# A change to a kernel

A Trainium2 kernel in raw Bass. Each change is traced through the code before it is run; then its result is given, and at the end why.

## The inputs

From the reference program:

~~~python
D_MODEL = 1024
BATCH = 1
SEQ = 1024
DEPTH = 1
DEC_BATCH = 8
DEC_SEQ = 4
PAST_LEN = 512
PAGE_SIZE = 128
SSM_WIDTH = D_MODEL // 2
SSM_GROUP = 16
N_SSM_GROUPS = SSM_WIDTH // SSM_GROUP
SSM_STATE = 64
N_HEADS = 8
HEAD_DIM = 64
ATTN_WIDTH = N_HEADS * HEAD_DIM
N_IDX_HEADS = 8
IDX_DIM = 64
TOPK_MAX = 256
Q_BLOCK = 128
N_BUCKETS = 32
MAX_DISTANCE = 128
D_FF = 4 * D_MODEL
EPS = 1e-6
IN_SPLITS = (SSM_WIDTH, ATTN_WIDTH, ATTN_WIDTH, ATTN_WIDTH, N_IDX_HEADS * IDX_DIM, IDX_DIM, N_IDX_HEADS, D_MODEL, D_MODEL)
D_IN = SSM_WIDTH + 3 * ATTN_WIDTH + N_IDX_HEADS * IDX_DIM + IDX_DIM + N_IDX_HEADS + 2 * D_MODEL
kernel_name = 'hybrid_s5_dsa_gated_decode_step'
~~~

The reference program's inputs, by name, type and shape:

~~~text
x_prompt: float32 [1, 1024, 1024]
x_sample: float32 [8, 4, 1024]
cache_k: float32 [1, 40, 128, 8, 64]
cache_v: float32 [1, 40, 128, 8, 64]
cache_kidx: float32 [1, 40, 128, 64]
state_ssm_re: float32 [1, 8, 32, 64]
state_ssm_im: float32 [1, 8, 32, 64]
page_table: int32 [8, 4]
rel_bias: float32 [32, 8]
norm1_g: float32 [1, 1024]
w_in: float32 [1, 1024, 4680]
q_norm_g: float32 [1, 64]
k_norm_g: float32 [1, 64]
ssm_a_re: float32 [1, 32, 64]
ssm_a_im: float32 [1, 32, 64]
ssm_log_dt: float32 [1, 32]
ssm_b_re: float32 [1, 32, 64, 16]
ssm_b_im: float32 [1, 32, 64, 16]
ssm_c_re: float32 [1, 32, 16, 64]
ssm_c_im: float32 [1, 32, 16, 64]
ssm_d: float32 [1, 512]
w_glu: float32 [1, 512, 512]
w_ssm_out: float32 [1, 512, 1024]
w_attn_out: float32 [1, 512, 1024]
w_o: float32 [1, 1024, 1024]
norm2_g: float32 [1, 1024]
w_up: float32 [1, 1024, 4096]
w_down: float32 [1, 4096, 1024]
~~~

## The kernel

This version passes the check below. Parts that the changes do not touch are left out, as marked.

~~~python
import math
from contextlib import ExitStack
import numpy as np
import concourse.bass as bass
from concourse import mybir
P = 128
D = 1024
KD = D // P
SEQ = 1024
NB, NS = 8, 4
T = SEQ + NB * NS
NT = SEQ // P + 1
H, HD = 8, 64
# ... lines 14 to 17 left out
NC = SEQ // L
# ... lines 19 to 26 left out
TOPK, TOPKS = 256, LS // 4
# ... lines 28 to 30 left out
NEG = 1e38
HIDE = 1e30
FIRST = TOPK // P
# ... lines 34 to 66 left out
def hybrid_kernel(nc, a, outs):
# ... lines 68 to 70 left out
    def sem(name):
        return nc.alloc_semaphore(name=name)
# ... lines 73 to 81 left out
    def view(off, *dims):
        n = int(np.prod(dims))
        assert off + n <= WORDS
        views[0] += 1
        skip = off % 8
        x = nc.alloc_sbuf_tensor_at(f"view{views[0]}_at{off}", [P, skip + n], F32,
                                    offset=ARENA_AT + 4 * (off - skip))
        return shaped(x[:, skip:skip + n], dims)
# ... lines 90 to 130 left out
    S = view(31896, 2, GP, SC)
# ... lines 132 to 192 left out
    at = 0
    for i in range(FIRST, NT - 1):
# ... lines 195 to 198 left out
    def keys_of(i):
        return P * (i + 1) if i < NT - 1 else LS
    all_scores = view(SC_AT, SC_WORDS)
    def scores(i):
        return all_scores[0:tw(i), sc_off[i]:sc_off[i] + keys_of(i)]
# ... lines 204 to 215 left out
    R = view(50600, 2, SEQ)
# ... lines 217 to 229 left out
    UNITS = [(i, h) for i in range(FIRST, NT - 1) for h in range(H)]
    PAIRS = len(UNITS) // 2 + 1
    SAMPLE = PAIRS - 2
    V_STEPS = [(n, k) for n in range(1, NT) for k in range(KD)]
    V_OF_PAIR = []
    for pair in range(PAIRS):
# ... lines 236 to 247 left out
    with nc.Block() as block:
# ... lines 249 to 303 left out
        def _(sp):
# ... lines 305 to 377 left out
            for n in range(NT):
                if n == NT - 1:
# ... lines 380 to 383 left out
                    sp.wait_ge(unit_mm, 2 * PAIRS)
# ... lines 385 to 429 left out
        def _(act):
            def square(i):
                act.wait_ge(x_in[i % NX], 16 * (i // NX + 1))
                n = tw(i)
                nc.scalar.activation(psum[0:n, 6:8, :], xt[i % NX][0:n, :].rearrange("p (a b) -> p a b", b=512),
                                     ACT.Square, accum_out=ss[0:n, i:i + 1]).then_inc(sq_done, 1)
# ... lines 436 to 537 left out
            for g in range(NG):
                for half in range(2):
                    nc.scalar.activation(
                        qiS[HD * g:HD * (g + 1)].rearrange("p b (m h) t -> p h m b t", h=2)[:, half, :, BG * g:BG * (g + 1)],
                        qiT[64 * half:64 * half + 64, :, SEQ + NS * BG * g:SEQ + NS * BG * (g + 1)]
# ... lines 543 to 562 left out
            for pair in range(PAIRS):
                for odd in range(2):
# ... lines 565 to 567 left out
                    if pair == SAMPLE:
                        nc.scalar.activation(Rb[odd], row[:, 0:LS], ACT.Relu, scale=HD ** -0.5).then_inc(relu_done, 1)
# ... lines 570 to 573 left out
                    nk_ = keys_of(UNITS[p][0])
                    nc.scalar.activation(R[:, p % 2, 0:nk_], row[:, 0:nk_], ACT.Relu, scale=HD ** -0.5).then_inc(relu_done, 1)
# ... lines 576 to 581 left out
        def _(dve):
# ... lines 583 to 593 left out
            def scale(i):
# ... lines 595 to 610 left out
            scale(0)
            mean(1)
            dve.wait_ge(g1_in, 16)
            for i in range(NT):
                if i + 1 < NT:
                    scale(i + 1)
# ... lines 617 to 763 left out
            for u, (i, h) in enumerate(UNITS):
# ... lines 765 to 767 left out
                nk_ = keys_of(i)
                sc_, r, w = scores(i), R[:, u % 2, 0:nk_], wsc[:, i, h:h + 1]
                if h == 0:
                    if i == 5:
                        dve.wait_ge(kern_st, 32)
                    v.tensor_scalar(sc_[:, 0:nk_ - P], r[:, 0:nk_ - P], w, None, ALU.mult)
                    v.scalar_tensor_tensor(sc_[:, nk_ - P:nk_], r[:, nk_ - P:nk_], w, tri, ALU.mult,
# ... lines 775 to 783 left out
        def _(pe):
# ... lines 785 to 897 left out
                pe.wait_ge(q, 4)
            pe.wait_ge(kern_ev, 8)
            def prompt_units(p):
                i, h = UNITS[p]
                nk_ = keys_of(i)
                u = ring_of(p)
                if u >= 2:
                    pe.wait_ge(relu_done, u - 1)
                for n0 in range(0, nk_, 512):
                    n1 = min(nk_, n0 + 512)
                    for odd in range(2):
                        half = slice(64 * odd, 64 * odd + 64)
                        last = mm(psum[:, 2 * ((u + odd) % 3) + n0 // 512, 0:n1 - n0], qiT[half, h // 2, i * P:(i + 1) * P],
                                  kiT[half, n0:n1], start=True, stop=True)
                        if n1 == nk_:
                            last.then_inc(unit_mm, 1)
            def pages_T(n):
                if n % BG == 0:
                    pe.wait_ge(pg_in[n // BG], 16 * BG * NPG)
                if n >= 1:
                    pe.wait_ge(pT_ev, n)
                for j in range(NPG):
                    last = tr(psum[0:HD, 7, j * P:(j + 1) * P], pg[:, n, j, :], ident)
                last.then_inc(pT_done, 1)
            def sample_units():
                pe.wait_ge(pT_ev, NB)
                pe.wait_ge(qiS_done, 4)
                pe.wait_ge(relu_done, 2 * SAMPLE - 1)
                for g in range(NG):
                    half = slice(HD * g, HD * (g + 1))
                    place = 2 * ((2 * SAMPLE + g) % 3)
                    for s_ in range(BG):
                        mm(psum[HR * s_:HR * (s_ + 1), place, :], qiS[half, BG * g + s_].rearrange("p h t -> p (h t)"),
                           kbT[s_][half, :], start=True, stop=True, tile_position=(HD * g, HR * s_))
                    for s_ in range(BG):
                        at_ = SEQ + NS * (BG * g + s_)
                        last = mm(psum[HR * s_:HR * (s_ + 1), place + 1, 0:NS],
                                  qiS[half, BG * g + s_].rearrange("p h t -> p (h t)"), kiT[half, at_:at_ + NS],
                                  start=True, stop=True, tile_position=(HD * g, HR * s_))
                    last.then_inc(unit_mm, 1)
            def sample_sums():
                pe.wait_ge(sel_done, NB)
                pe.wait_ge(relu_done, 2 * SAMPLE + 2)
                for g in range(NG):
                    for n0, n1 in ((0, PAST), (PAST, LS)):
                        last = mm(psum[0:NB * NS, SUMS + n0 // PAST, 0:n1 - n0], wsel[:, g, :], Rb[g][:, n0:n1],
                                  start=(g == 0), stop=(g == NG - 1))
                last.then_inc(sacc_done, 1)
            for pair in range(PAIRS):
                if pair == SAMPLE:
                    sample_units()
                else:
                    prompt_units(2 * pair if pair < SAMPLE else 2 * pair - 2)
                if pair == PAIRS - 1:
                    sample_sums()
                for n, k in V_OF_PAIR[pair]:
                    project_v(n, k)
                if pair in PAGE_OF_PAIR:
                    pages_T(PAGE_OF_PAIR[pair])
    nc.clear_and_free_semaphores([
        *x_in, par_loaded, g1_in, ident_done, zeroed, sq_done, mean_done, root_done, x_scaled,
        xT_done, sc_done, h_hi_done, h_lo_done, par_T, c_T, c_ev, dt_done, act_par, par_ready, u_mm, u_ev, u_st,
        tabs, kern_mm, kern_ev, kern_st, bt_T, *bt_ev, relb_done, bias_mm, bias_ev, *bias_st, dve_chain,
        pt_in, *pg_in, wi_st, v_mm, v_out, *v_st,
        wcol_in, ki_st, mm_done, ev_done, kw_T, kw_ev, wsc_done, qiS_done, unit_mm, relu_done, acc_done, pT_done, pT_ev,
        sacc_done, sel_done])
    nc.all_engine_barrier()
    st_in = view(45304 + WC, 2, P)
    Uy = view(36568, G, YC)
    M = view(40952, G, P)
    turn = view(36568, 2, GP, NC)
    turn_t = [view(o, GP * (NC // 2)) for o in (40664, 41688)]
    rot = [view(40664 + GP // 2 * NC * n, GP // 2, NC) for n in range(4)]
    vst = view(45304, 2, WC)
    wglu = view(27288, 4, AW)
    sgl = view(29336, 2, TH)
    nrm = view(30360, 3, WC)
    sqb = view(31128, 2, WC)
    gst = view(45048, 2, TH)
# ... lines 977 to 983 stand in the diff
    ysG = (view_r("ys_hi", 6424, 4, T), view_r("ys_lo", 2200, 4, T))
    masks = view(50600, 2 * (SC_WORDS // 4)).bitcast(BF16)
    WIDE = NT - 3
    wide_masks = view(50600 + sc_off[WIDE] // 2, (keys_of(WIDE) + keys_of(WIDE + 1)) // 2)
    NTK = NT - FIRST
    bits = [small(NTK) for _ in range(2)]
    keep_b, thr_b = (x.bitcast(I32) for x in bits)
    thr_f = bits[1]
    cnt = small(NTK)
    kvec = small(NTK)
    need = small(NTK)
    allow = small(NTK)
    allow2 = small(NTK)
    nudge = small(NTK)
    ONE_ULP = 2.0 ** -24 * (1 + 2.0 ** -12)
    ACT_TILES = (3, 6, 7)
    ALONE = 3
    H4 = WC // HD
    msq = small(2, H4)
    tb_in = sem("tb_in")
    def mask_of(i):
        return masks[0:tw(i), sc_off[i]:sc_off[i] + keys_of(i)]
    def counting(i):
        return all_scores[0:tw(i), 0:keys_of(i)] if i >= WIDE else wide_masks[0:tw(i), 0:keys_of(i)]
    def rounds_by_v(n):
        return ALONE + max(0, (n - 1) // 2)
    def rounds_by_gate(j):
        if j < 6:
            return ALONE + 4 + (2 * j) // 3
        if j < 27:
            return SCAN_AT + (j - 6) // 2
        return min(32, SCAN_AT + 10 + (4 * (j - 27)) // 5)
    def skew(h, rows_, cols):
        return bass.AP(tensor=bias_dram.tensor, offset=h * P * 3 * P + P - 1, ap=[[3 * P - 1, rows_], [1, cols]])
    GJ = [(c, m, t3) for c in range(8) for m in range(2) for t3 in range(3)]
    QJ = [(which, c, i) for which in range(2) for c in range(2) for i in range(NT)]
    LJ = [(m, t3) for m in range(4) for t3 in range(3)]
    VA = 3
    S0 = VA
    I0 = S0 + len(VSETS)
    V0 = [n if n < VA else I0 + 1 + n - VA for n in range(NT)]
    G0 = I0 + 1 + NT - VA
    Y0 = G0 + len(GJ)
    Q0 = Y0 + len(VSETS)
    L0 = Q0 + len(QJ)
    BANKS = 6
    SCAN_AT = 11
    def k_stores(n, slot):
        return len([m for m in range(2 * NT, n) if m % 3 == slot])
    with nc.Block() as block:
        mm_done = sem("s3_mm")
        out_done = sem("s3_out")
        m_zero = sem("s3_m_zero")
        m_in = sem("s3_m_in")
        uy_in = sem("s3_uy_in")
        st_loaded = sem("s3_st_loaded")
        pool_chain = sem("s3_pool_chain")
        turned = sem("s3_turned")
        scanned = sem("s3_scanned")
        v_st = [sem("s3_v_st0"), sem("s3_v_st1")]
        g_st = [sem("s3_g_st0"), sem("s3_g_st1")]
        ys_st = [sem("s3_ys_st0"), sem("s3_ys_st1")]
        yt_in = [sem(f"s3_yt_in{m}") for m in range(4)]
        gelu_done = sem("s3_gelu")
        state_T = sem("s3_state_T")
        so_done = sem("s3_so")
        so_st = sem("s3_so_st")
        masked = sem("s3_masked")
        thr_done = sem("s3_thr")
        act_counted = sem("s3_act_counted")
        dve_chain = sem("s3_dve_chain")
        sq_done = sem("s3_sq")
        mean_done = sem("s3_mean")
        root_done = sem("s3_root")
        bank_free = sem("s3_bank_free")
        nrm_done = sem("s3_nrm")
        T_done = sem("s3_T")
        T_ev = sem("s3_T_ev")
        k_st = [sem(f"s3_k_st{q}") for q in range(3)]
# ... lines 1063 to 1066 left out
        def _(sp):
# ... lines 1068 to 1104 left out
            for h in range(H):
                sp.dma_start(Tb[:, h, :], skew(h, P, 2 * P)).then_inc(tb_in, 16)
# ... lines 1107 to 1172 left out
        def _(act):
            counted = [ALONE]
            def count_until(r_end):
                while counted[0] < r_end:
                    act.wait_ge(thr_done, counted[0] + 1)
                    for i in ACT_TILES:
                        j = i - FIRST
                        nc.scalar.activation(mask_of(i), scores(i), ACT.Sign, bias=thr_f[:, j:j + 1], scale=-1.0,
                                             accum_out=cnt[:, j:j + 1]).then_inc(act_counted, 1)
# ... lines 1182 to 1231 left out
            def evac_T(n):
                which, c, i = QJ[n]
                act.wait_ge(T_done, n + 1)
                nc.scalar.activation((qT, kT)[which][:, 2 * c:2 * c + 2, i * P:i * P + tw(i)],
                                     psum[:, 6 + n % 2, 0:2 * P].rearrange("p (m t) -> p m t", t=P)[:, :, 0:tw(i)],
                                     ACT.Copy, scale=1.0 if which else HD ** -0.5).then_inc(T_ev, 1)
            for n, (which, c, i) in enumerate(QJ):
# ... lines 1239 to 1249 left out
                if n in (2 * NT, 2 * NT + 6):
                    for mm_ in range(n // (2 * NT + 6) * 2, n // (2 * NT + 6) * 2 + 2):
                        act.wait_ge(yt_in[mm_], 16)
                        nc.scalar.activation(y2[:, mm_, 0:SEQ].rearrange("p (c t) -> p t c", t=L), Yt[:, mm_, :, 0:NC],
                                             ACT.Gelu_apprx_tanh).then_inc(gelu_done, 1)
                        nc.scalar.activation(y2[:, mm_, SEQ:T].rearrange("p (b t) -> p t b", t=NS), Yt[:, mm_, 0:NS, NC + 1:YC],
# ... lines 1256 to 1358 left out
        def _(dve):
# ... lines 1360 to 1368 left out
            tiles = list(range(FIRST, NT))
# ... lines 1370 to 1372 left out
            for j, i in enumerate(tiles):
                k_ = TOPK if i < NT - 1 else TOPKS
                v.memset(allow[:, j:j + 1], float(keys_of(i) - k_))
                link(v.memset(allow2[:, j:j + 1], float(keys_of(i) - (2 * k_ if i in ACT_TILES else k_))))
            link(v.tensor_copy(allow_p, allow2))
            link(v.tensor_copy(r8_p, r8))
            def count(op, of):
                for j, i in enumerate(tiles):
                    if i in of:
                        ins = v.tensor_scalar(mask_of(i), scores(i), thr_f[0:tw(i), j:j + 1], None, op, ALU.add,
                                              accum_out=cnt[0:tw(i), j:j + 1])
# ... lines 1384 to 1431 left out
                if r < ALONE:
                    link(count(ALU.is_lt, tiles))
                    link(v.tensor_tensor(cnt if r == 0 else keep_b, cnt, allow, ALU.is_le))
                else:
                    link(count(ALU.is_lt, [i for i in tiles if i not in ACT_TILES]))
                    dve.wait_ge(act_counted, len(ACT_TILES) * (r - ALONE + 1))
                    link(v.tensor_tensor(keep_b, cnt, allow_p, ALU.is_le))
                if r == 0:
                    link(v.tensor_scalar(base_p, cnt, -1.0, None, ALU.add))
                else:
                    link(v.scalar_tensor_tensor(base_p, keep_b, bit, base_p, ALU.logical_shift_left, ALU.bitwise_xor))
            link(v.tensor_copy(thr_b, base_p))
            link(count(ALU.is_gt, tiles))
            past = slice(0, NTK - 1)
            link(v.tensor_tensor(nudge[:, past], cnt[:, past], kvec[:, past], ALU.is_ge))
            link(v.scalar_tensor_tensor(need[:, past], thr_f[:, past], -1.0, thr_f[:, past], ALU.mult, ALU.max))
            link(v.tensor_tensor(nudge[:, past], nudge[:, past], need[:, past], ALU.mult))
            link(v.scalar_tensor_tensor(thr_f[:, past], nudge[:, past], ONE_ULP, thr_f[:, past], ALU.mult, ALU.add))
            link(count(ALU.is_gt, ACT_TILES))
            link(v.tensor_tensor(need, kvec, cnt, ALU.subtract))
            for j, i in enumerate(tiles):
                s_, w, m_ = scores(i), tw(i), mask_of(i)
                c = counting(i)
                link(v.tensor_scalar(m_, s_, thr_f[0:w, j:j + 1], None, ALU.is_equal))
                link(v.tensor_tensor_scan(c, m_, m_, 0.0, ALU.add, ALU.max))
                link(v.scalar_tensor_tensor(m_, c, need[0:w, j:j + 1], m_, ALU.is_le, ALU.mult))
                link(v.scalar_tensor_tensor(m_, s_, thr_f[0:w, j:j + 1], m_, ALU.is_le, ALU.subtract))
                if i < NT - 1:
                    link(v.tensor_scalar(m_, m_, -HIDE, None, ALU.mult))
            v.memset(mark, 0.0).then_inc(masked, 1)
            def stat(n):
                r = own(QJ[n][2])
                ms = msq[r, n % 2, :]
                dve.wait_ge(sq_done, n + 1)
                if n >= 2:
                    dve.wait_ge(bank_free, n - 1)
                link(v.tensor_reduce(ms, sqb[r, n % 2, :].rearrange("p (h d) -> p h d", d=HD), AX.X, ALU.add))
                link(v.tensor_scalar(ms, ms, 1.0 / HD, EPS, ALU.mult, ALU.add))
                v.reciprocal(ms, ms).then_inc(mean_done, 1)
            def apply(n):
                which, c, i = QJ[n]
                r = own(i)
                w = tw(i)
                dve.wait_ge(root_done, n + 1)
                if n >= 3:
                    dve.wait_ge(T_done, n - 2)
                    if k_stores(n, n % 3):
                        dve.wait_ge(k_st[n % 3], 16 * k_stores(n, n % 3))
                out = nrm[r, n % 3, :].rearrange("p (h d) -> p h d", d=HD)
                v.tensor_tensor(out, psum[r, (Q0 + n) % BANKS, 0:WC].rearrange("p (h d) -> p h d", d=HD),
                                msq[r, n % 2, :].unsqueeze(2).broadcast_to([w, H4, HD]), ALU.mult).then_inc(bank_free, 1)
                dve.wait_ge(bank_free, n + 1)
                g = (qg, kg)[which]
                v.tensor_tensor(out, out, g[r, :].unsqueeze(1).broadcast_to([w, H4, HD]), ALU.mult).then_inc(nrm_done, 1)
            for n in range(len(QJ)):
                stat(n)
                if n:
                    apply(n - 1)
            apply(len(QJ) - 1)
            dve.wait_ge(gelu_done, 8)
            for j, (m, t3) in enumerate(LJ):
                dve.wait_ge(sig_done, j + 1)
                cols = slice(TH * t3, TH * (t3 + 1))
                v.tensor_tensor(ys_raw[:, m, cols], y2[:, m, cols], sgl[:, j % 2, :], ALU.mult).then_inc(glu_done, 1)
    spent = [tb_in, mm_done, out_done, m_zero, m_in, uy_in, st_loaded, pool_chain, turned, scanned, *v_st, *g_st, *ys_st,
             *yt_in, gelu_done, state_T, so_done, so_st, masked, thr_done, act_counted, dve_chain, sq_done, mean_done,
             root_done, bank_free, nrm_done, T_done, T_ev, *k_st, wglu_in, sig_done, glu_done]
    ya_raw = view(10648, 4, T)
    yaT = (view_r("ya_hi", 14872, 4, T), view_r("ya_lo", 10648, 4, T))
    vsb = view(27544, NT - 1, AW)
    vnew = [view(31640 + AW * b, AW) for b in range(5)]
    Pb = view(34712, 2, SEQ)
    PTs = [view(o + 512 * n, 4, P) for o in (32664, 21144) for n in range(4)]
    inv_b = [view(o, H, HD) for o in (25240, 25752)]
    inv_T = [view(o, 4, P) for o in (26264, 26776)]
    Kp = [view(19096, NPG, AW), view(6424, NPG, AW), view(8472, NPG, AW), qT[:, :, 0:AW], view(27544, NPG, AW),
          view(21144, NPG, AW), view(19096, NPG, AW), qT[:, :, 0:AW]]
    Vp = [view(23192, NPG, AW), view(14872, NPG, AW), view(16920, NPG, AW), view(25240, NPG, AW), view(29592, NPG, AW),
# ... lines 1510 to 1515 stand in the diff
    nmax2 = small(2, 2)
    k_in = [sem(f"k_in{q}") for q in range(NB)]
    v_in = [sem(f"v_in{q}") for q in range(NB)]
    PAIRS = [(i, m) for i in range(NT - 1) for m in range(4)]
    NPAIR = len(PAIRS)
    WIDE_ROWS = 4
    U_WIDE = 4 * WIDE_ROWS
    ON_ACT, ON_DVE = 0, 1
    groups = []
    p_groups = []
    inv_group = {}
    for u, (i, m) in enumerate(PAIRS):
        p_groups.append([])
        for hh in range(2):
            for b0 in range(0, i + 1, 4):
                eng = hh if i < WIDE_ROWS else (ON_ACT if b0 else ON_DVE)
                p_groups[u].append(len(groups))
                groups.append((u, hh, b0, min(4, i + 1 - b0), eng))
        if i and m == (1 if i < WIDE_ROWS else 0):
            inv_group[i - 1] = len(groups)
            groups.append((u, 0, -1, 4, ON_ACT))
    inv_group[NT - 2] = len(groups)
    groups.append((NPAIR, 0, -1, 4, ON_ACT))
    def turn_bank(g):
        return 4 + g % 2 if groups[g][0] < U_WIDE else 6
    def taken(g, eng):
        return len([n for n in range(g + 1) if groups[n][4] == eng])
    def slot(g):
        return len([n for n in range(g) if groups[n][2] >= 0])
    def in_slot(n):
        return [g for g in range(len(groups)) if groups[g][2] >= 0][n]
    def last_of(u, hh):
        return [g for g in p_groups[u] if groups[g][1] == hh][-1]
    def values_bank(i):
        return 6 + i % 2 if i < WIDE_ROWS else 7
    def page_of(sp, b, j):
        return sp.value_load(pt[0:1, b * NPG + j:b * NPG + j + 1], min_val=0, max_val=n_phys - 1)
    def load_page(sp, dst, name, page, done):
        sp.dma_start(dst, a[name].rearrange("l n r h d -> (l n) r (h d)")[bass.ds(page, 1)]
                     .rearrange("n r e -> (n r) e")).then_inc(done, 16)
    def load_new_v(sp, b):
        sp.dma_start(vnew[b % 5][0:NS, :], nv[1][NS * b:NS * (b + 1), :]).then_inc(v_in[b], 16)
    page_ids = {}
    def read_pages(sp, b):
        for j in range(NPG):
            page_ids[b, j] = page_of(sp, b, j)
    def load_keys(sp, b):
        for j in range(NPG):
            load_page(sp, Kp[b][:, j, :], "cache_k", page_ids[b, j], k_in[b])
    def load_values(sp, b):
        for j in range(NPG):
            load_page(sp, Vp[b][:, j, :], "cache_v", page_ids[b, j], v_in[b])
    def row_bank(u, hh):
        if u < U_WIDE:
            return 2 * (u % 2) + hh
        return 2 * ((2 * (u - U_WIDE) + hh) % 3)
    def row_of(u, hh):
        nk_ = keys_of(PAIRS[u][0])
        b0 = row_bank(u, hh)
        return psum[:, b0:b0 + (nk_ + 511) // 512, :].rearrange("p a b -> p (a b)")[:, 0:nk_]
    with nc.Block() as block:
        first_in = sem("s6_first_in")
        rest_in = sem("s6_rest_in")
        pool_done = sem("s6_pool")
        qk_done = sem("s6_qk")
        bias_done = sem("s6_bias")
        max_done = sem("s6_max")
        exp_done = sem("s6_exp")
        pT_done = sem("s6_pT")
        out_of = [sem("s6_out_act"), sem("s6_out_dve")]
        pv_done = sem("s6_pv")
# ... lines 1587 to 1592 stand in the diff
                sp.dma_start(vsb[:, 4 * part:4 * part + 4], nv[0].rearrange("(j p) e -> p j e", p=P)
                             [:, 4 * part:4 * part + 4]).then_inc(done, 16)
            for b in range(4):
                for h in range(H):
                    r0 = H * NS * b + NS * h
                    sp.dma_start(TbS[r0:r0 + NS, :], skew(h, NS, P + NS)).then_inc(rest_in, 16)
            for b in range(2):
                load_new_v(sp, b)
            for b in range(3):
                read_pages(sp, b)
                load_keys(sp, b)
                load_values(sp, b)
            for b in range(3, NB):
                read_pages(sp, b)
            sp.wait_ge(qk_done, 2 * U_WIDE)
            load_keys(sp, 3)
            sp.wait_ge(rest_in, 16 * (4 * H + 1))
        @block.gpsimd
        def _(pool):
            pool.memset(Qbd, 0.0).then_inc(pool_done, 1)
            pool.tensor_copy(eselb[0:NB * NS], hideb[0:NB * NS, 0:NB * NS].rearrange("p (b t) -> p b t", t=NS)
                             .unsqueeze(2).broadcast_to([NB * NS, NB, H, NS]))
            pool.wait_ge(pool_done, 1)
            for m in range(4):
                for half in range(2):
# ... lines 1618 to 1623 stand in the diff
            def rows_free(u):
                if u > U_WIDE:
                    pe.wait_ge(exp_done, 2 * u - 1)
                elif u == U_WIDE:
                    pe.wait_ge(exp_done, 2 * u)
                elif u >= 2:
                    pe.wait_ge(exp_done, 2 * u - 2)
                if u == U_WIDE + 1:
                    for eng in (ON_ACT, ON_DVE):
                        last_g = [g for g in p_groups[U_WIDE - 1] if groups[g][4] == eng][-1]
                        pe.wait_ge(out_of[eng], taken(last_g, eng))
            def products(u, n0, last_span):
                i, m = PAIRS[u]
                n1 = min(keys_of(i), n0 + 512)
                for hh in range(2):
                    rs = slice(64 * hh, 64 * hh + 64)
                    ins = mm(psum[:, row_bank(u, hh) + n0 // 512, 0:n1 - n0], qT[rs, m, i * P:(i + 1) * P], kT[rs, m, n0:n1],
                             start=True, stop=i >= FIRST)
                    if last_span and i >= FIRST:
                        ins.then_inc(qk_done, 1)
            def logits(u):
                i = PAIRS[u][0]
                rows_free(u)
                spans = list(range(0, keys_of(i), 512))[::-1]
                for n0 in spans:
                    products(u, n0, n0 == 0)
                if i < FIRST:
                    for hh in range(2):
                        mm(psum[:, row_bank(u, hh), i * P:(i + 1) * P], identb, trib, start=False,
                           stop=True).then_inc(qk_done, 1)
            def bank_free(g):
                before = g - 1 if turn_bank(g) == 6 else g - 2
                if before >= 0 and turn_bank(before) == turn_bank(g):
                    eng = groups[before][4]
                    pe.wait_ge(out_of[eng], taken(before, eng))
                elif turn_bank(g) == 6:
                    pe.wait_ge(y_done, WIDE_ROWS - 1)
            def turn_p(u, n):
                g = p_groups[u][n]
                _, hh, b0, cnt_, _ = groups[g]
                pe.wait_ge(exp_done, 2 * u + hh + 1)
                bank_free(g)
                for b in range(cnt_):
                    last = tr(psum[:, turn_bank(g), b * P:(b + 1) * P], Pb[:, hh, (b0 + b) * P:(b0 + b + 1) * P], ident)
                last.then_inc(pT_done, 1)
            def values(u, j0, j1):
                i, m = PAIRS[u]
                if j0 == 0:
                    if u == 0:
                        pe.wait_ge(first_in, 16)
                    if (i, m) == (4, 0):
                        pe.wait_ge(rest_in, 16 * (4 * H + 1))
                    if m == 0 and i >= 2:
                        pe.wait_ge(y_done, i - 1 if i < WIDE_ROWS else i)
                    for eng in (ON_ACT, ON_DVE):
                        last_g = [g for g in p_groups[u] if groups[g][4] == eng][-1]
                        pe.wait_ge(out_of[eng], taken(last_g, eng))
                for j in range(j0, j1):
                    for hh in range(2):
                        h = 2 * m + hh
                        g = [g for g in p_groups[u] if groups[g][1] == hh][j // 4]
                        last = mm(psum[64 * hh:64 * hh + 64, values_bank(i), m * P:(m + 1) * P],
                                  vsb[:, j, h * HD:(h + 1) * HD], PTs[slot(g) % 8][:, j % 4, :],
                                  start=(j == 0), stop=(j == i))
                if j1 == i + 1:
                    last.then_inc(pv_done, 1)
            def inverses(i):
                g = inv_group[i]
                bank_free(g)
                pe.wait_ge(inv_done, i + 1)
                x = inv_b[i % 2].rearrange("p h d -> p (h d)")
                for m in range(4):
                    last = tr(psum[:, turn_bank(g), m * P:(m + 1) * P], x[:, m * P:(m + 1) * P], ident)
                last.then_inc(pT_done, 1)
            def narrow(u):
                i, m = PAIRS[u]
                logits(u + 1)
                turn_p(u, 0)
                turn_p(u, 1)
                if m == 1 and i:
                    inverses(i - 1)
                if u:
                    values(u - 1, 0, PAIRS[u - 1][0] + 1)
            def wide(u):
                i, m = PAIRS[u]
                blocks = PAIRS[u - 1][0] + 1
                c1 = blocks // 2
                c2 = blocks - 1 if m == 0 else blocks
                if u + 1 < NPAIR:
                    rows_free(u + 1)
                    products(u + 1, 512, False)
                turn_p(u, 0)
                if u + 1 < NPAIR:
                    products(u + 1, 0, True)
                turn_p(u, 1)
                values(u - 1, 0, c1)
                turn_p(u, 2)
                values(u - 1, c1, c2)
                turn_p(u, 3)
                if m == 0:
                    values(u - 1, c2, blocks)
                    inverses(i - 1)
            logits(0)
            for u in range(U_WIDE):
                narrow(u)
            for u in range(U_WIDE, NPAIR):
                wide(u)
            inverses(NT - 2)
            values(NPAIR - 1, 0, NT - 1)
        @block.vector
        def _(dve):
            v = nc.vector
            def row_max(u, hh):
                i, m = PAIRS[u]
                nk_ = keys_of(i)
                near = min(nk_, 2 * P)
                n = 2 * u + hh
# ... lines 1741 to 1756 stand in the diff
                if slot(g) >= 8:
                    dve.wait_ge(pv_done, groups[in_slot(slot(g) - 8)][0] + 1)
                w = groups[g][3]
                v.tensor_copy(PTs[slot(g) % 8][:, 0:w, :],
                              psum[:, turn_bank(g), 0:w * P].rearrange("p (b t) -> p b t", t=P)).then_inc(out_of[ON_DVE], 1)
            def invert(i):
                dve.wait_ge(exp_done, H * (i + 1))
                v.reciprocal(rsum[:, i, :], rsum[:, i, :]).then_inc(recip_done, 1)
                dve.wait_ge(recip_done, i + 1)
                if i >= 2:
                    dve.wait_ge(pT_done, inv_group[i - 2] + 1)
                v.tensor_copy(inv_b[i % 2], rsum[:, i, :].unsqueeze(2).broadcast_to([P, H, HD])).then_inc(inv_done, 1)
            def finish(i):
                dve.wait_ge(pv_done, 4 * (i + 1))
                dve.wait_ge(out_of[ON_ACT], taken(inv_group[i], ON_ACT))
                v.tensor_tensor(ya_raw[:, :, i * P:(i + 1) * P], psum[:, values_bank(i), :].rearrange("p (m t) -> p m t", t=P),
                                inv_T[i % 2], ALU.mult).then_inc(y_done, 1)
            dve.wait_ge(tb_in, 16 * H)
            row_max(0, 0)
            row_max(0, 1)
            for u, (i, m) in enumerate(PAIRS[:U_WIDE]):
                row_max(u + 1, 0)
                row_max(u + 1, 1)
                if m == 0 and i:
                    invert(i - 1)
                evac(u, 1)
                if m == 2 and i:
                    finish(i - 1)
            invert(WIDE_ROWS - 1)
            for u in range(U_WIDE, NPAIR):
                i, m = PAIRS[u]
                evac(u, 0)
                if m == 1:
                    finish(i - 1)
                if u + 1 < NPAIR:
                    row_max(u + 1, 0)
                evac(u, 2)
                if u + 1 < NPAIR:
                    row_max(u + 1, 1)
                if m == 3:
                    invert(i)
            finish(NT - 2)
        @block.scalar
        def _(act):
            def evac(u, n):
                g = p_groups[u][n]
                act.wait_ge(pT_done, g + 1)
                if slot(g) >= 8:
                    act.wait_ge(pv_done, groups[in_slot(slot(g) - 8)][0] + 1)
                w = groups[g][3] * P
                nc.scalar.activation(PTs[slot(g) % 8].rearrange("p b t -> p (b t)")[:, 0:w], psum[:, turn_bank(g), 0:w],
                                     ACT.Copy).then_inc(out_of[ON_ACT], 1)
            def take_inverses(i):
                g = inv_group[i]
                act.wait_ge(pT_done, g + 1)
                if i >= 2:
                    act.wait_ge(y_done, i - 1)
                nc.scalar.activation(inv_T[i % 2].rearrange("p m t -> p (m t)"), psum[:, turn_bank(g), :],
                                     ACT.Copy).then_inc(out_of[ON_ACT], 1)
            def exps(u, hh):
                i, m = PAIRS[u]
                act.wait_ge(max_done, 2 * u + hh + 1)
                if u:
                    act.wait_ge(pT_done, last_of(u - 1, hh) + 1)
                nc.scalar.activation(Pb[:, hh, 0:keys_of(i)], row_of(u, hh), ACT.Exp, bias=nmax2[:, u % 2, hh:hh + 1],
                                     scale=1.0 if i < FIRST else -1.0,
                                     accum_out=rsum[:, i, 2 * m + hh:2 * m + hh + 1]).then_inc(exp_done, 1)
            exps(0, 0)
            exps(0, 1)
            for u, (i, m) in enumerate(PAIRS[:U_WIDE]):
                evac(u, 0)
                if m == 1 and i:
                    take_inverses(i - 1)
                exps(u + 1, 0)
                exps(u + 1, 1)
            for u in range(U_WIDE, NPAIR):
                i, m = PAIRS[u]
                if u > U_WIDE:
                    exps(u, 1)
                evac(u, 1)
                if u + 1 < NPAIR:
                    exps(u + 1, 0)
                evac(u, 3)
                if m == 0:
# ... lines 1841 to 1847 stand in the diff
    PTb = view(39048, NPG + 1, P)
    o_sb = view(36264, AW)
    Ps = view(49564, NG, LS)
    srs = small(NG)
    nmaxS = small(NG)
    wb = [view(o, 2, 4, P) for o in (51224, 38824)]
    wbh = [view_r(f"wb_hi{q}", o, 2, 4, P) for q, o in enumerate((37800, 40792))]
    wbl = [view_r(f"wb_lo{q}", o, 2, 4, P) for q, o in enumerate((36776, 41816))]
    wb_in = [sem("wb_in0"), sem("wb_in1")]
    wb_hi_done = sem("wb_hi")
    wb_lo_done = sem("wb_lo")
    def load_wb(eng, m):
        for r, name in enumerate(("w_ssm_out", "w_attn_out")):
            eng.dma_start(wb[m % 2][:, r], a[name].rearrange("l (k p) e -> p (l k) e", p=P)
                          [:, :, m * P:(m + 1) * P]).then_inc(wb_in[m % 2], 16)
    def own_rows(y, g, half):
        cols = slice(SEQ + NS * BG * g, SEQ + NS * BG * (g + 1))
        return y[64 * half:64 * half + 64, :, cols].rearrange("p m (b t) -> p m b t", t=NS)
    def diagonal(half):
        x = psum[64 * half:64 * half + 64, 4:6, :].rearrange("p a b -> p (a b)")
        x = x[:, NS * half:NS * half + 4 * (P + 2 * NS)].rearrange("p (m s) -> p m s", m=4)[:, :, 0:P]
        return x.rearrange("p m (b s) -> p m b s", s=HR)[:, :, :, 0:NS]
    with nc.Block() as block:
        smp_done = sem("s7_smp")
        kT_done = sem("s7_kT")
        kT_act = sem("s7_kT_act")
        kT_dve = sem("s7_kT_dve")
        qk_done = sem("s7_qk")
        bias_done = sem("s7_bias")
        max_done = sem("s7_max")
        exp_done = sem("s7_exp")
        recip_done = sem("s7_recip")
        pT_done = sem("s7_pT")
        pT_act = sem("s7_pT_act")
        pT_dve = sem("s7_pT_dve")
        pv_done = sem("s7_pv")
        o_done = sem("s7_o")
        oT_done = sem("s7_oT")
        hi_done = sem("s7_hi")
        lo_done = sem("s7_lo")
        high_done = sem("s7_high")
        low_done = sem("s7_low")
        @block.sync
        def _(sp):
            load_new_v(sp, 2)
            load_new_v(sp, 3)
            load_keys(sp, 4)
            load_values(sp, 3)
            load_keys(sp, 5)
            sp.wait_ge(kT_done, 4)
            load_keys(sp, 6)
            sp.wait_ge(kT_done, 16)
            load_keys(sp, 7)
            load_new_v(sp, 4)
            load_values(sp, 4)
            load_values(sp, 5)
            sp.wait_ge(kT_done, 4 * 5)
            load_values(sp, 7)
            sp.wait_ge(kT_done, 4 * 6)
            load_values(sp, 6)
            sp.wait_ge(pv_done, 1)
            for b in range(5, NB):
                load_new_v(sp, b)
            load_wb(sp, 0)
        @block.tensor
        def _(pe):
            mm, tr = nc.tensor.matmul, nc.tensor.transpose
            def keys_T(b):
                pe.wait_ge(k_in[b], 16 * NPG)
                for m in range(4):
                    n = 4 * b + m
                    if n >= 3:
                        pe.wait_ge((kT_act, kT_dve)[(n - 3) % 2], (n - 3) // 2 + 1)
                    for j in range(NPG):
                        last = tr(psum[:, TURNS[n % 3], j * P:(j + 1) * P], Kp[b][:, j, m * P:(m + 1) * P], ident)
                    last.then_inc(kT_done, 1)
            def logits(g):
                if g:
                    pe.wait_ge(exp_done, g)
                for n0, n1 in ((0, 512), (512, LS)):
                    mm(psum[:, 2 + n0 // 512, 0:n1 - n0], eselb[0:HR, BG * g:BG * (g + 1)].rearrange("p b h t -> p (b h t)"),
                       mask_of(NT - 1)[:, n0:n1], start=True, stop=False)
# ... lines 1930 to 1982 left out
        def _(dve):
# ... lines 1984 to 1993 left out
            def row_max(g):
                dve.wait_ge(qk_done, g + 1)
                x = psum[:, 2:4, :].rearrange("p a b -> p (a b)")
                v.tensor_tensor(x[:, PAST - P:LS], x[:, PAST - P:LS], TbS, ALU.add).then_inc(bias_done, 1)
                dve.wait_ge(bias_done, g + 1)
                v.tensor_reduce(nmaxS[:, g:g + 1], x[:, 0:LS], AX.X, ALU.max, negate=True).then_inc(max_done, 1)
# ... lines 2000 to 2019 left out
            v.tensor_copy(k_smp, kT[:, :, SEQ:T]).then_inc(smp_done, 1)
# ... lines 2021 to 2038 left out
        def _(act):
# ... lines 2040 to 2046 left out
            def exps(g):
                act.wait_ge(max_done, g + 1)
                nc.scalar.activation(Ps[:, g, :], psum[:, 2:4, :].rearrange("p a b -> p (a b)")[:, 0:LS], ACT.Exp,
                                     bias=nmaxS[:, g:g + 1], accum_out=srs[:, g:g + 1]).then_inc(exp_done, 1)
# ... lines 2051 to 2074 left out
            for m in range(4):
                nc.scalar.activation(yaT[0][:, m, 0:SEQ], ya_raw[:, m, 0:SEQ], ACT.Copy).then_inc(high_done, 1)
# ... lines 2077 to 2083 left out
        def _(pool):
# ... lines 2085 to 2089 left out
            for m in range(4):
                pool.wait_ge(high_done, 4 + m + 1)
                nc.gpsimd.tensor_tensor(yaT[1][:, m, 0:SEQ], ya_raw[:, m, 0:SEQ], f32(yaT[0][:, m, 0:SEQ]),
# ... lines 2093 to 2302 left out
    def piece(n):
# ... lines 2304 to 2307 left out
        return e, t0, w, max(0, min(w, SEQ - t0))
# ... lines 2309 to 2317 left out
    with nc.Block() as block:
# ... lines 2319 to 2371 left out
        y_done = sem("s9_y")
# ... lines 2373 to 2377 left out
        def _(sp):
# ... lines 2379 to 2506 left out
            for n in range(20):
# ... lines 2508 to 2511 left out
                else:
                    sp.wait_ge(y_done, n + 1 - sum(1 for m in Y_DVE if m < n))
                if wp:
                    sp.dma_start(y_prompt[0, t0:t0 + wp, cols], yout[0:wp, n % 8, :]).then_inc(y_st[n % 8], 16)
                if wp < w:
                    r0 = t0 + wp - SEQ
# ... lines 2518 to 2522 left out
        def _(pe):
# ... lines 2524 to 2651 left out
            for mt in range(4):
                if mt < 3:
                    pe.wait_ge(y_done, (2, 4, 5)[mt])
# ... lines 2655 to 2659 left out
            for mt in range(2):
                pe.wait_ge(y_done, (7, 9)[mt])
                down(n, mt)
            pe.wait_ge(drained, 4 * n)
            for i in range(5):
                if i in (0, 4):
                    pe.wait_ge(y_done, 10 if i == 0 else 11)
                turn_back(2, 4 + i % 4, i)
            for mt in range(2, 4):
                pe.wait_ge(y_done, 15)
# ... lines 2670 to 2674 left out
        def _(act):
# ... lines 2676 to 2786 left out
            def take_y(n):
# ... lines 2788 to 2793 left out
                nc.scalar.activation(yout[0:w, n % 8, :], psum[0:w, bank, :], ACT.Copy).then_inc(y_done, 1)
# ... lines 2795 to 2952 left out
        def _(dve):
# ... lines 2954 to 2970 left out
            def scale(q, part=range(KD)):
# ... lines 2972 to 3097 left out
            for n in range(len(OJ)):
# ... lines 3099 to 3101 left out
                if n == 23:
                    scale(0, range(0, 4))
                if n == 24:
                    scale(0, range(4, KD))
                    mean(1)
                if n == 25:
                    scale(1, range(0, 4))
                if n == 26:
                    scale(1, range(4, KD))
                if n == 28:
                    mean(2)
                if n == 29:
                    scale(2)
# ... lines 3115 to 3125 left out
            scale(3)
# ... lines 3127 to 3197 left out
OUTPUTS = [(1, SEQ, D), (NB, NS, D),
           (1, 1, SEQ, H, HD), (1, 1, SEQ, H, HD), (1, 1, SEQ, HD), (1, 1, G, SP_), (1, 1, G, SP_),
# ... lines 3200 to 3214 left out
~~~

## The check

Each version is built for the chip and then run in the instruction-level simulator with its race detector on. The run must end, and the outputs must be finite and agree with the reference within bounds. A version can fail by a data race, a semaphore race, a deadlock, NaN or inf, wrong values, a read of memory that it has not written, or a refusal by the build. The simulator fills memory that was never written with NaN and refuses most reads of bytes that still belong to an earlier tile. The race detector takes semaphore waits and drains, with what follows from them, as order. Queue order serves between TensorE's matmuls and transposes, except in the row-tile case below; on another engine it does not order a compute instruction's write after an earlier compute instruction's read, whatever the distance. It also counts as data races, when nothing orders them, two engines on one PSUM bank and 32-partition quadrant, reads included; two matmuls from different row tiles of one tiling mode into one bank and quadrant; and two Pool instructions in which different Q7 cores both read or both write the same 16 partitions, the cores being counted from each operand's start partition. A wait on an engine's compute instruction covers its earlier compute instructions. Most reads of SBUF or PSUM bytes last written under another tensor's name are refused, padding included.

## Change 1, to the kernel above

~~~diff
--- before.py
+++ after.py
@@ -977,7 +977,7 @@
     y2 = view(32344, 4, T)
     so = view(31640, 4 * P)
     Yt = view(45860, 4, L, YC)
-    Tb = view(36856, H, 2 * P)
+    Tb = view(36760, H, 2 * P)
     qT = view(39832, 4, T)
     kT = view(44056, 4, T)
     ys_raw = view(2200, 4, T)
@@ -1510,6 +1510,7 @@
           qT[:, :, AW:2 * AW], view(21144, NPG, AW), view(27544, NPG, AW)]
     Qbd = view(48280, NB, 4, H * NS)
     TbS = view(49304, P + NS)
+    head_mask = [view(o, SEQ) for o in (38808, 49564)]
     eselb = view(49436, P).bitcast(BF16).rearrange("p (b h t) -> p b h t", h=H, t=NS)
     rsum = small(NT - 1, H)
     nmax = small(2)
@@ -1587,6 +1588,7 @@
         recip_done = sem("s6_recip")
         inv_done = sem("s6_inv")
         y_done = sem("s6_y")
+        hmask_done = sem("s6_hmask")
         @block.sync
         def _(sp):
             for part, done in ((0, first_in), (1, rest_in)):
@@ -1618,6 +1620,17 @@
                     rs, h = slice(64 * half, 64 * half + 64), 2 * m + half
                     pool.tensor_copy(Qbd[rs, :, m, NS * h:NS * (h + 1)],
                                      qT[rs, m, SEQ:T].rearrange("p (b t) -> p b t", t=NS)).then_inc(pool_done, 1)
+            pool.wait_ge(tb_in, 16 * H)
+            for u in range(4 * FIRST, NPAIR):
+                i, m = PAIRS[u]
+                far = keys_of(i) - 2 * P
+                for hh in range(2):
+                    if u > 4 * FIRST:
+                        pool.wait_ge(max_done, 2 * (u - 1) + hh + 1)
+                    if m == 0:
+                        pool.tensor_copy(head_mask[hh][:, 0:far], mask_of(i)[:, 0:far])
+                    nc.gpsimd.tensor_tensor(head_mask[hh][:, far:far + 2 * P], mask_of(i)[:, far:far + 2 * P],
+                                            Tb[:, 2 * m + hh, :], ALU.add).then_inc(hmask_done, 1)
         @block.tensor
         def _(pe):
             mm, tr = nc.tensor.matmul, nc.tensor.transpose
@@ -1741,16 +1754,18 @@
                 nmax = nmax2[:, u % 2, hh:hh + 1]
                 dve.wait_ge(qk_done, n + 1)
                 x = row_of(u, hh)
-                v.tensor_tensor(x[:, nk_ - near:nk_], x[:, nk_ - near:nk_], Tb[:, 2 * m + hh, 2 * P - near:2 * P],
-                                ALU.add).then_inc(bias_done, 1)
-                dve.wait_ge(bias_done, n + 1)
+                if i < FIRST:
+                    v.tensor_tensor(x[:, nk_ - near:nk_], x[:, nk_ - near:nk_], Tb[:, 2 * m + hh, 2 * P - near:2 * P],
+                                    ALU.add).then_inc(bias_done, 1)
+                    dve.wait_ge(bias_done, n + 1)
                 if u >= 2:
                     dve.wait_ge(exp_done, n - 3)
                 if i < FIRST:
                     v.tensor_reduce(nmax, x, AX.X, ALU.max, negate=True).then_inc(max_done, 1)
                 else:
-                    v.tensor_tensor_reduce(out=x, in0=x, in1=mask_of(i), scale=-1.0, scalar=3e38, op0=ALU.add, op1=ALU.min,
-                                           accum_out=nmax).then_inc(max_done, 1)
+                    dve.wait_ge(hmask_done, n - 8 * FIRST + 1)
+                    v.tensor_tensor_reduce(out=x, in0=x, in1=head_mask[hh][:, 0:nk_], scale=-1.0, scalar=3e38, op0=ALU.add,
+                                           op1=ALU.min, accum_out=nmax).then_inc(max_done, 1)
             def evac(u, n):
                 g = p_groups[u][n]
                 dve.wait_ge(pT_done, g + 1)
@@ -1841,7 +1856,7 @@
                     take_inverses(i - 1)
             take_inverses(NT - 2)
     spent += [v8_st, *w_raw_in, w_hi_done, w_lo_done, uc_in, first_in, rest_in, pool_done, qk_done, bias_done, max_done, exp_done, pT_done, *out_of, pv_done, recip_done,
-              inv_done, y_done]
+              inv_done, y_done, hmask_done]
     KTs = [view(o, 4, LS) for o in (34200, 36856, 46120, 44056)]
     TURNS = (0, 1, 5)
     k_smp = view(38920, 4, NB * NS)
~~~

### Trace

1. The hunks in order.
- `Tb` moves from word 36856 to 36760; size `H * 2 * P` = 2048 words.
- New `head_mask`, two views of `SEQ` = 1024 words at 38808 and 49564.
- New semaphore `hmask_done` in the s6 block.
- New Pool loop: waits on `tb_in` and `max_done`, reads `mask_of(i)` and `Tb`, writes `head_mask[hh]`, increments `hmask_done`.
- `row_max`: the bias add and `bias_done` remain only for `i < FIRST`; later rows wait on `hmask_done` and read `head_mask[hh]`.
- `hmask_done` joins `spent`.

2. Constants. `TOPK = 256` gives `FIRST = 2`, `NT = 9`, `T = 1056`, `NPAIR = 32`, `U_WIDE = 16`. The Pool loop runs u = 8..31, that is i = 2..7.

3. Where does the moved `Tb` land? It covers 36760..38807. `Pb = view(34712, 2, SEQ)` ends at 36759, so s6 has no overlap there. `y2 = view(32344, 4, T)` ends at 36567. `Tb` is loaded in s3 (`sp.dma_start(Tb[:, h, :], skew(h, P, 2 * P))`), where `Uy` and `turn` start at 36568. `turn_t[0]` starts at 40664 with `turn` below it, so the old range 36856..38903 and the new range both lie over `turn`. The wait before that load is in left-out lines 1068 to 1104. `Uy`, `turn` and the `Tb` load overlapped in the old range too.

4. `head_mask[0]` covers 38808..39831: it starts where `Tb` ends and stops one word short of `qT` at 39832. Among its later tenants, `KTs[1]`, `k_smp` at 38920, `PTb` at 39048 and `wb[1]` at 38824 are declared for s7.

5. `head_mask[1]` covers 49564..50587. `eselb = view(49436, P)` ends at 49563 and `masks` starts at 50600, so it fits the gap. `Ps = view(49564, NG, LS)` is written by `exps(g)` in s7 under its own name before use. Both offsets lie below views already in use, so the arena does not grow.

6. Operands. `mask_of(i)` is BF16 in SBUF, `Tb` and `head_mask` are F32 in SBUF; no Pool operand is in PSUM. The `tensor_tensor_reduce` keeps one tensor input from PSUM (`x`) and one from SBUF, both starting at partition 0. `tw(i)` is left out; the old line paired `mask_of(i)` with the 128-partition `x`, which fixes 128 partitions for i < 8. Shapes agree: `far + 2 * P = keys_of(i) = nk_`. At i = 2, `far` = 384 − 256 = 128; at i = 7, `far` = 768 and the end is 1024, inside the view.

7. Is everything read first written under its name? For row i, m = 0 writes `[0:far]` and `[far:far + 256]`; m = 1..3 rewrite only the last 256 columns. The far part is the same mask for all heads of a row, so `head_mask[hh][:, 0:nk_]` is complete. `masks` is written in s3, and its use across the block boundary is the one the old DVE read relied on with no wait of its own; the `Qbd` copies on Pool likewise read s3 results. `Tb` is covered by `pool.wait_ge(tb_in, 16 * H)`, the full count of eight DMAs.

8. Values. The old row gave −(x + bias + mask), the new one −(x + (mask + bias)). With mask 0 the sums match; with mask −1e30 both are about 1e30 and `Exp` with scale −1.0 gives 0. For i ≥ 2, `near` = 256, so the old slice `2 * P - near:2 * P` equals `Tb[:, 2 * m + hh, :]`. Results agree.

9. `hmask_done` counts. Pool increments once per (u, hh), 48 in all. DVE waits for `n - 8 * FIRST + 1` = n − 15: n = 16 (u = 8, hh = 0) needs 1, n = 17 needs 2, n = 40 needs 25, n = 63 needs 48. Each matches its producer. One engine increments it, and the increment on the add also covers the earlier `tensor_copy`, as a wait on an engine's compute instruction covers its earlier compute instructions.

10. Can Pool overwrite `head_mask[hh]` under a DVE read? The previous reader is `row_max(u - 1, hh)`, which raises `max_done` to `2 * (u - 1) + hh + 1`; Pool waits for exactly that: u = 9, hh = 0 waits 17, u = 31, hh = 1 waits 62. At u = 8 no reader precedes. The same chain orders Pool's rewrite after its own earlier write: write, `hmask_done`, DVE reduce, `max_done`, write. At u = 12 (i = 3) the copy to `[0:256]` overlaps the u = 11 add on `[128:384]`, and the wait for 23 + hh stands before it.

11. Neighbours on Pool, with the warning of the Trainium skill, GPSIMD Engine Reference, that consecutive Pool instructions are no barrier between Q7 cores. Within one trip the copy and the add write and read disjoint columns, all operands starting at partition 0, so core k keeps partitions 16k..16k+15 each time. Do the `Qbd` copies conflict? With `half = 1` they start at partition 64, so core 0 handles partitions 64..79 there, but of `qT` and `Qbd`, while the new instructions touch `masks`, `Tb` and `head_mask`. No byte is shared. The existing copies already alternate starts 0 and 64 and follow `eselb` with only `pool_done` 1 as a wait. The two hh trips reread the same mask columns from the same cores.

12. What goes with the removed bias add? It took `dve.wait_ge(bias_done, n + 1)` along for i ≥ 2. `bias_done` now reaches 16, and rows i < 2 wait for n + 1 ≤ 16. No other printed s6 line waits on it. The reduce still follows `dve.wait_ge(qk_done, n + 1)` for the matmul's write of `x`, and `dve.wait_ge(exp_done, n - 3)` for `nmax2`. PSUM accesses per row drop from two to one, on the same banks, inside the same window between `qk_done` and `max_done`.

13. Can the waits form a cycle? Pool trip (u, hh) needs `row_max(u - 1, hh)`, which needs Pool trip (u − 1, hh). DVE issues `row_max` in rising n and Pool produces in rising n, waiting only for n − 2. Trip u = 8 needs `tb_in` alone. No PE or ACT line waits on `hmask_done`; they depend on Pool's new work only through DVE. The chain advances to n = 63.

14. Did the removed `bias_done` wait also order DVE's `invert`, `evac` or `finish`? Each carries its own waits (`exp_done`, `recip_done`, `pT_done`, `pv_done`, `out_of`). For `inv_b[i % 2]` the wait on `pT_done` closes the reuse. For `x`, the earlier ACT read is ordered through `rows_free` on PE and then `qk_done`.

15. Weighing. Addresses tile exactly, counts match, values are unchanged. The riskiest new access is Pool's rewrite of `head_mask[hh]` after the DVE read, closed by `pool.wait_ge(max_done, 2 * (u - 1) + hh + 1)`. The remaining uncertainty lies in left-out lines around the `Tb` load and in the mixed BF16 and F32 operands on Pool, on which the Trainium skill does not say anything against. The forecast is a pass.

Verdict before the run: it passes the check (chance of passing: 80 in 100).

### Result

The version failed with a data race.

~~~text
RaceCondition: Serialization hazard (Pool instruction with Q7 core 0 reading SBUF partitions 64-79 then Pool instruction with Q7 core 4 reading SBUF partitions 64-79): the earlier instruction is Pool instruction #115 and engine Pool is only synchronized with Pool instructions through #106 when the current instruction issues; two Q7 cores both reading, or both writing, the same 16 SBUF partitions at the same time can corrupt data and hang the Pool engine (seen on trn2 hardware). Make the Pool engine wait for the earlier instruction's completion before it issues the current one.
Earlier instruction:
I-8493 :  PL TensorCopy out=[dt.float32@view141_at48280_8052_set+65660:[[1024, 64], [128, 8], [1, 4]]] in=[dt.float32@view94_at39832_3163_set+274528:[[4224, 64], [1, 32]]]  update:S[s6_pool]++1
Current instruction:
I-8495 :  PL TensorCopy wait:S[tb_in]>=128 out=[dt.float32@view143_at38808_8054_set:[[1024, 128], [1, 128]]] in=[dt.bfloat16@view97_at50600_3168_set:[[4740, 128], [1, 128]]] 
~~~

## Trying a fix

The message names two reads of partitions 64-79. The earlier one, Pool #115, is the last `Qbd` copy (m = 3, half = 1): its operand starts at partition 64, so core 0 reads 64-79. The current one is the new `head_mask[0]` copy at u = 8, whose 128-partition operand starts at 0, so core 4 reads 64-79. Different bytes do not excuse that, contrary to step 11. Pool is synchronized only through #106, the memset behind `pool.wait_ge(pool_done, 1)`; #107 is the `eselb` copy, #108 to #115 the eight `Qbd` copies. `tb_in` orders no Pool instruction. The new loop needs completion of all eight copies: 1 + 8 = 9 on `pool_done`. One wait before the loop suffices, since every operand inside it starts at partition 0.

~~~diff
--- before.py
+++ after.py
@@ -1621,4 +1621,5 @@
                     pool.tensor_copy(Qbd[rs, :, m, NS * h:NS * (h + 1)],
                                      qT[rs, m, SEQ:T].rearrange("p (b t) -> p b t", t=NS)).then_inc(pool_done, 1)
+            pool.wait_ge(pool_done, 9)
             pool.wait_ge(tb_in, 16 * H)
             for u in range(4 * FIRST, NPAIR):
~~~

The wait for 9 makes Pool wait for every `Qbd` copy, and through queue completion for the `eselb` copy, before any core starts the 128-partition work. The memset and the eight copies give exactly 9 and need nothing from the new loop, so no deadlock arises. No space changes. What remains is a fault hidden behind the first: the moved `Tb` against left-out lines, or the mixed-dtype Pool add. Both look unlikely. Chance of passing: 88 in 100.

The patched version passed the check.

The run confirms that a wait for 9 on `pool_done` closes the reported pair and that no second fault was hidden behind it; the patched version was not run on a chip. The section on the fix asks for all eight `Qbd` copies, but only the four with `half = 1` put a partition group on another core than the new loop does; the last of these is the eighth copy, so the count must still be 9. The patch cures the fault with a real completion order. It gives up only the overlap of the `Qbd` and `eselb` copies with the first `head_mask` copy. No other printed Pool line of the new loop needs mending.

## Why change 1 failed

The rule comes from the check's description and the message: two unordered Pool instructions race when different Q7 cores both read, or both write, the same 16 partitions. The tensors need not be the same.

In the passing kernel the two halves of the `Qbd` copies touch disjoint partitions, and `pool.wait_ge(pool_done, 1)` separates the 128-partition memset from them.

The message reports corruption and hangs seen on trn2 hardware.

The trace in hindsight. Step 11 reached the pair and closed it wrongly. It noted that "core 0 handles partitions 64..79 there" and then dismissed the pair with "No byte is shared." That assumed the hazard needs common bytes, whereas the check's rule speaks of "the same 16 partitions". The step never mapped the 128-partition `head_mask` copy to its cores for that group, nor looked for a wait between the two; `max_done` is skipped at u = 8 by `if u > 4 * FIRST`.

The step also leaned on "The existing copies already alternate starts 0 and 64". Those copies cover 0-63 and 64-127, so two different cores never meet on one partition group, which makes them no precedent.

Step 15 therefore named the wrong riskiest access. The counts in steps 9, 10 and 12 hold, and the trace named no fault at all. The patched version leaves them unchanged.

To carry over. When a Pool instruction is added before or after Pool instructions whose operands start at another partition, map Q7 cores to 16-partition groups from each start partition, whatever the tensors. Where two different cores both read, or both write, one group, look for a wait between them that covers the earlier instruction's completion, on its own semaphore or on that of something ordered after it.
